# A change to a kernel

A Trainium2 kernel in raw Bass. Each change is traced through the code before it is run; then its result is given, and at the end why.

## The inputs

From the reference program:

~~~python
D_MODEL = 1024
BATCH = 1
SEQ = 512
DEPTH = 2
DEC_BATCH = 8
DEC_SEQ = 4
PAST_LEN = 1024
PAGE_SIZE = 128
M_HEADS = 4
M_HEAD_DIM = D_MODEL // 8
M_WIDTH = M_HEADS * M_HEAD_DIM
CONV_WIDTH = 4
M_CHUNK = 64
A_HEAD_DIM = 64
A_HEADS = (D_MODEL // 2) // A_HEAD_DIM
A_KV_HEADS = A_HEADS // 2
A_GROUP = A_HEADS // A_KV_HEADS
A_WIDTH = A_HEADS * A_HEAD_DIM
A_KV_WIDTH = A_KV_HEADS * A_HEAD_DIM
IDX_HEADS = 8
IDX_DIM = 64
TOPK_MAX = 256
Q_BLOCK = 128
ROPE_THETA = 10000.0
D_FF = ((8 * D_MODEL // 3 + 255) // 256) * 256
NORM_EPS = 1e-6
PROJ_SPLITS = (M_WIDTH, M_WIDTH, M_WIDTH, M_WIDTH, M_HEADS, M_HEADS,
               A_WIDTH, A_KV_WIDTH, A_KV_WIDTH, IDX_HEADS * IDX_DIM, IDX_DIM, IDX_HEADS)
D_IN = sum(PROJ_SPLITS)
MIX_WIDTH = M_WIDTH + A_WIDTH
kernel_name = "hybrid_mlstm_dsa_decoder_step"
_drawn_inputs = setup_inputs
def setup_inputs(seed: int = 0) -> dict:
    key = jax.random.key(seed)
    ks = jax.random.split(key, 24)
    n_pages = PAST_LEN // PAGE_SIZE
    n_used = DEC_BATCH * n_pages
    n_pool = n_used + n_used // 4
    def nrm(k, shape, scale=1.0):
        return scale * jax.random.normal(k, shape, jnp.float32)
    page_table = jax.random.permutation(ks[5], n_pool)[:n_used].reshape(DEC_BATCH, n_pages).astype(jnp.int32)
    b_gate = jnp.concatenate([nrm(ks[13], (DEPTH, M_HEADS), 0.1),
                              3.0 + nrm(ks[14], (DEPTH, M_HEADS), 0.5)], axis=-1)
    return {
        "x_prompt": nrm(ks[0], (BATCH, SEQ, D_MODEL)),
        "x_sample": nrm(ks[1], (DEC_BATCH, DEC_SEQ, D_MODEL)),
        "cache_k": nrm(ks[2], (DEPTH, n_pool, PAGE_SIZE, A_KV_HEADS, A_HEAD_DIM)),
        "cache_v": nrm(ks[3], (DEPTH, n_pool, PAGE_SIZE, A_KV_HEADS, A_HEAD_DIM)),
        "cache_kidx": nrm(ks[4], (DEPTH, n_pool, PAGE_SIZE, IDX_DIM)),
        "page_table": page_table,
        "state_C": nrm(ks[6], (DEPTH, DEC_BATCH, M_HEADS, M_HEAD_DIM, M_HEAD_DIM), 0.1),
        "state_n": nrm(ks[7], (DEPTH, DEC_BATCH, M_HEADS, M_HEAD_DIM), 0.1),
        "state_m": nrm(ks[8], (DEPTH, DEC_BATCH, M_HEADS)),
        "state_conv": nrm(ks[9], (DEPTH, DEC_BATCH, CONV_WIDTH - 1, 2 * M_WIDTH)),
        "g_mix": 1.0 + nrm(ks[10], (DEPTH, D_MODEL), 0.1),
        "w_in": nrm(ks[11], (DEPTH, D_MODEL, D_IN), D_MODEL ** -0.5),
        "conv_w": nrm(ks[12], (DEPTH, CONV_WIDTH, 2 * M_WIDTH), CONV_WIDTH ** -0.5),
        "b_gate": b_gate,
        "g_mout": 1.0 + nrm(ks[15], (DEPTH, M_WIDTH), 0.1),
        "g_q": 1.0 + nrm(ks[16], (DEPTH, A_HEAD_DIM), 0.1),
        "g_k": 1.0 + nrm(ks[17], (DEPTH, A_HEAD_DIM), 0.1),
        "w_out": nrm(ks[18], (DEPTH, MIX_WIDTH, D_MODEL), MIX_WIDTH ** -0.5),
        "g_ffn": 1.0 + nrm(ks[19], (DEPTH, D_MODEL), 0.1),
        "w_gate_up": nrm(ks[20], (DEPTH, D_MODEL, 2 * D_FF), D_MODEL ** -0.5),
        "w_down": nrm(ks[21], (DEPTH, D_FF, D_MODEL), D_FF ** -0.5),
    }
def setup_inputs(seed=0):
    import zlib
    import numpy as np
    out = dict(_drawn_inputs(seed))
    spreads = {}
    factors = {'g_q': 2.869}
    for name, (base, spread) in spreads.items():
        noise = np.random.default_rng([zlib.crc32(name.encode()), seed]).standard_normal(out[name].shape)
        drawn = base * np.exp(spread * noise) if base else spread * noise
        out[name] = __import__('jax').numpy.asarray(drawn.astype(out[name].dtype))
    for name, factor in factors.items():
        out[name] = (out[name] * factor).astype(out[name].dtype)
    return out
~~~

## The kernel

This version passes the check below. Parts that the changes do not touch are left out, as marked.

~~~python
from contextlib import ExitStack
import concourse.bass as bass
from concourse import mybir
F32 = mybir.dt.float32
F32R = mybir.dt.float32r
F16 = mybir.dt.float16
I32 = mybir.dt.int32
ACT = mybir.ActivationFunctionType
ALU = mybir.AluOpType
AX = mybir.AxisListType
P = 128
D = 1024
KT = D // P
SEQ = 512
DB, DT = 8, 4
NS = DB * DT
T = SEQ + NS
HALF = T // 2
# ... lines 19 to 24 left out
MH = 4
KVH, QH, IH, HD = 4, 8, 8, 64
DFF = 2816
FT = DFF // P
EPS = 1e-6
NEG = -1e30
GONE = -3e38
KEYS = PAST + NS
TOPK_P, TOPK_S = 128, 256
QUARTER = PAST // 4
CUT_TESTS = 32
AP_STEPS = 5
HEADS = (0, 2, 1, 3, 4, 6, 5, 7)
CUT_STEPS = (2, 4, 8, 10, 12, 14, 18, 20, 22)
CUT_STATE = len(CUT_STEPS)
CUT_KEYS = CUT_STATE + 9
PICK_STEPS = (3, 7, 13, 17, 23)
# ... lines 42 to 47 stand in the diff
         + [("tok", c, 512) for c in (IQ, AQ, AK, MV, MO)]
         + [("conv", MQ, 512), ("conv", MK, 512)]
         + [("out", 0, 512), ("out", 512, 512)] + [("ffn", 256 * j, 256) for j in range(FT // 2)]
         + [("down", P * j, P) for j in range(KT)])
CONV0 = 1 + 5 * 5
OUT0 = CONV0 + 8
FFN0 = OUT0 + 8
DOWN0 = FFN0 + 2 * FT
SLOTS = {"small": 1, "tok": 5, "conv": 4, "out": 4, "ffn": 4, "down": 1}
EARLY = 3
ROWS_AT, FOLD_AT = 4, (None, 1, 1, 1, 6)
SMALL = [(0, 64, IK), (64, 68, MI), (68, 76, IK + 64), (76, 96, 0), (96, 100, MI + MH)]
ROW_KEY, ROW_IN, ROW_W, ROW_FORGET, NSMALL = 0, 64, 68, 96, 100
# ... lines 61 to 65 left out
CONST = [("ident", P), ("ones", P), ("cos", 160), ("sin", 160), ("bcm", NS), ("blk", DB), ("rep", 2 * P),
         ("sel", MH * P), ("newpen", NS), ("pen0", P)]
# ... lines 68 to 72 left out
def build(nc, A, O):
    ctx = ExitStack()
    with ctx:
# ... lines 76 to 108 left out
        s_sscore = sem("sscore")
# ... lines 110 to 130 left out
        s_conv_silu = sem("conv_silu")
# ... lines 132 to 135 left out
        s_dec_copied = sem("dec_copied")
# ... lines 137 to 154 left out
        s_kicopy = sem("kicopy")
# ... lines 156 to 162 left out
        s_s_dt = sem("s_dt")
# ... lines 164 to 177 left out
        s_pt_copied = sem("pt_copied")
# ... lines 179 to 211 left out
        s_sscore_copied = sem("sscore_copied")
        s_s_small = sem("s_small")
# ... lines 214 to 231 left out
        s_dve_chain = sem("dve_chain")
# ... lines 233 to 238 left out
        x = sb("x", KT * T)
        rawr = sb("rawr", 3 * 576)
# ... lines 241 to 256 left out
        negM = sb("negM", T, MH)
# ... lines 258 to 264 left out
        with ExitStack() as mixing:
            ring, proj, xn, cq, qk2, R4 = (mixing.enter_context(nc.sbuf_tensor(name, [P, cols], F32)) for name, cols in (
                ("ring", 2 * 4096),
                ("proj", 13860),
                ("xn", KT * T),
                ("cq", KT * T),
                ("qk2", KT * T),
                ("R4", 4224)))
        ring_low, h_high, x_high, x_low, w_split_even, w_split_odd = (ctx.enter_context(nc.sbuf_tensor(name, [P, cols], F32R)) for name, cols in (
            ("ring_low", 2 * 4096), ("h_high", 13860), ("x_high", KT * T), ("x_low", KT * T), ("w_split_even", KT * T), ("w_split_odd", 4096)))
        psum = ctx.enter_context(nc.psum_tensor("psum", [P, 8 * 512], F32))
        def ps(bank, n=1):
            return psum[:, 512 * bank:512 * (bank + n)]
        def const(name, rows=P):
            a, n = CAT[name]
            return con[0:rows, a:a + n]
        ident, ones = const("ident"), const("ones")
# ... lines 282 to 286 left out
        sq2v = proj[:, 8720:8720 + KT * T].rearrange("p (k t) -> p k t", k=KT)
        rstd_in, rstd_conv = R4[:, 0:T], x[:, 1024:1024 + T]
        x_spill = nc.dram_tensor("x_spill", (P, KT * T), F32).ap()
# ... lines 290 to 300 left out
        qk = proj[:, 3600:7440].rearrange("p (t h d) -> p t h d", t=5, h=12)
# ... lines 302 to 304 left out
        hid = proj[:, 0:FT * T].rearrange("p (f t) -> p f t", f=FT)
        htok = proj[:, 400:2960].rearrange("p (t h d) -> p t h d", t=5, h=MH)
        kw = xn[:, 0:2560].rearrange("p (t h d) -> p t h d", t=5, h=MH)
        raw = [rawr[:, 576 * (m % 3):576 * (m % 3) + 576] for m in range(8)]
# ... lines 309 to 315 left out
        gr = ([rawr[0:MH, T * r:T * r + T] for r in range(3)]
              + [proj[0:MH, 8720 + T * r:8720 + T * r + T] for r in range(4)])
# ... lines 318 to 320 left out
        rm, ra = pen[0:MH, 0:T], pen[0:MH, T:2 * T]
# ... lines 322 to 342 left out
        sds = small[0:NS, 0:P].rearrange("p (h t) -> p h t", h=MH)
        dec_bc = small[:, 256:288]
# ... lines 345 to 356 left out
        s_pt = [buf.rearrange("p (g c) -> p g c", g=9) for buf in (proj[:, 11824:12976], rawr[:, 0:1152])]
        s_value = (ps(7)[:, 0:256], ps(0)[:, 0:256])
        s_logit = (psum[:, 0:KEYS], psum[:, 3 * 512 - NS:3 * 512 - NS + KEYS])
        small_ss = rawr[:, 1024:1084].rearrange("p (t h) -> p t h", t=5)
# ... lines 361 to 363 left out
        winter = tiny[0:MH, 10:42]
        decT = tiny[0:8, 42:46]
        acol = gcols[:, 0:60].rearrange("p (t q h) -> p t q h", t=5, q=3)
# ... lines 367 to 388 left out
        def sig(f):
            return rawr[:, T * (f % 2):T * (f % 2) + T].rearrange("p (h t) -> p h t", h=2)
# ... lines 391 to 397 left out
        rstd_ffn = pen[:, 0:T]
        hh = h_high[:, 0:FT * T].rearrange("p (f t) -> p f t", f=FT)
        def hid_low(f):
            buf, c = (x_high, T * f) if f < 8 else (x_low, T * (f - 8)) if f < 16 else (w_split_odd, T * (f - 16))
            return buf[:, c:c + T]
# ... lines 403 to 416 left out
        small_slab = rawr[:, 0:KT * NSMALL].rearrange("p (k n) -> p k n", k=KT)
        small_high, small_low = (w_split_odd[:, c:c + KT * NSMALL].rearrange("p (k n) -> p k n", k=KT) for c in (768, 768 + KT * NSMALL))
        small_rows = proj[0:NSMALL, 3600:3600 + T]
# ... lines 420 to 457 left out
        def sync_layer(block, l):
            @block.sync
            def _(sp):
# ... lines 461 to 481 left out
                sp.dma_start(pen[0:MH, 0:2 * T], A["gate_rows"][:, :]).then_inc(s_gate_in, 16)
# ... lines 483 to 515 left out
                sp.dma_start(O["k_p"][lay, 0, :, :, :].rearrange("a (t p) h d -> p (a t) (h d)", p=P), qk[:, 0:4, 8:12, :].rearrange("p t h d -> p t (h d)")).then_inc(s_kv_stored, 16)
                sp.dma_start(O["k_s"][lay, :, :, :, :].rearrange("a b t h d -> (a b t) (h d)"), qk[0:NS, 4, 8:12, :].rearrange("p h d -> p (h d)")).then_inc(s_kv_stored, 16)
# ... lines 518 to 520 left out
                sp.dma_start(negM_rows, negM[:, 0:SEQ]).then_inc(s_negm_bc, 16)
# ... lines 522 to 534 left out
                sp.wait_ge(s_a_s, 4 * QH)
# ... lines 536 to 575 left out
        def pool_layer(block, l):
            @block.gpsimd
            def _(pool):
# ... lines 579 to 665 left out
                pool.wait_ge(s_pv, 4 * QH)
                pool.memset(pen_wide, 0.0)
                pool.memset(kiT[:, :], 0.0).then_inc(s_prepared, 1)
                def mask_keys(h):
                    pool.tensor_tensor(kmask.rearrange("p (b d) -> p b d", b=DB), kw[0:NS, 4, h, :].unsqueeze(1).broadcast_to([NS, DB, P]),
                                       const("blk", NS).unsqueeze(2).broadcast_to([NS, DB, P]), ALU.mult).then_inc(s_kmask_ready, 1)
# ... lines 672 to 674 left out
                pool.wait_ge(s_dec_copied, 1)
                for h in range(MH):
                    pool.tensor_tensor(c0[:, :, h, :], c0[:, :, h, :], dec_bc[:, DB * h:DB * h + DB].unsqueeze(2).broadcast_to([P, DB, P]), ALU.mult)\
# ... lines 678 to 712 left out
        def act_layer(block, l):
            @block.scalar
            def _(act):
                chain = [0]
                def step(ins):
                    chain[0] += 1
                    ins.then_inc(s_act_chain, 1)
                    act.wait_ge(s_act_chain, chain[0])
# ... lines 721 to 745 left out
                def conv_silu(m):
                    act.wait_ge(s_conv_z, m + 1)
                    row, new = conv_row(m), conv_samples(m)
                    act.activation(row[:, 0:SEQ], row[:, 0:SEQ], ACT.Silu)
                    if m < MH:
                        act.wait_ge(s_prepared, 3)
                        act.activation(own_queries(m), new, ACT.Silu)
                    act.activation(row[:, SEQ:T].rearrange("p (b t) -> p b t", b=DB), new, ACT.Silu).then_inc(s_conv_silu, 1)
                def place_history(m):
                    if m == 0:
                        act.wait_ge(s_qk_ready, 1)
                    if m >= 3:
                        act.wait_ge(s_conv_z, m - 2)
# ... lines 759 to 765 stand in the diff
                        act.wait_ge(s_a_max, n + 1)
                        if h == 0 and j >= 2:
# ... lines 768 to 773 stand in the diff
                        act.wait_ge(s_pt_turned, m + 1)
                        if m >= 2:
                            act.wait_ge(s_pv, m - 1)
                        act.activation(a_pt[m % 2][:, 0:w], ps(6)[:, 0:w], ACT.Copy).then_inc(s_pt_copied, 1)
                for k in range(KT):
                    act.wait_ge(s_xn_scaled, k + 1)
                    act.activation(xh[:, k, :], xgv[:, k, :], ACT.Copy).then_inc(s_xn_high, 1)
                    act.activation(sq1v[:, k, :], xv[:, k, :], ACT.Square).then_inc(s_sq1, 1)
                rstd_of(5, s_sum1, s_rstd1, rstd_in.rearrange("p (h t) -> p h t", h=2))
                act.wait_ge(s_rstd_cols, 1)
                act.wait_ge(s_gate_read, 1)
                step(act.activation(gr[2], gr[1], ACT.Abs))
                step(act.activation(gr[2], gr[2], ACT.Exp, scale=-1.0))
                act.activation(gr[2], gr[2], ACT.Ln, bias=1.0).then_inc(s_gate_log, 1)
                token_parts = [[(0, 512, qi[:, :, 0:8, :])],
                               [(256 * a, 256, qk[:, :, 4 * a:4 * a + 4, :].rearrange("p t (c b) d -> p t b c d", c=2)) for a in range(2)],
                               [(0, 256, qk[:, :, 8:12, :]), (256, 256, va)], [(0, 512, mv[:, :, :, 0:P])], [(0, 512, mo)]]
# ... lines 791 to 795 left out
                act.activation(gr[5][:, 0:SEQ], gr[0][:, 0:SEQ], ACT.Exp, bias=negM[:, SEQ - 1:SEQ])
                act.activation(gr[5][:, SEQ:T], gr[5][:, SEQ:T], ACT.Exp)
                act.activation(winter, winter, ACT.Exp).then_inc(s_gate_exps, 1)
# ... lines 799 to 809 left out
                def head_rstd(h0, h1, part):
                    act.wait_ge(s_qk_sums, part)
                    sums = [small_ss[0:rows, t, h0:h1] for rows, t in ((P, slice(0, 4)), (NS, slice(4, 5)))]
                    for v in sums:
                        ins = act.activation(v, v, ACT.Ln, bias=eps[0:v.shape[0], :], scale=1.0 / HD)
                    step(ins)
                    for v in sums:
                        ins = act.activation(v, v, ACT.Exp, scale=-0.5)
                    ins.then_inc(s_qk_rstd, 1)
# ... lines 819 to 823 left out
                head_rstd(0, QH, 1)
# ... lines 825 to 837 left out
                    if n == 19:
                        keep_parts(4)
                def copy_index_keys(b):
                    for hf in range(2):
                        act.wait_ge(s_kiturn, 2 * b + hf + 1)
                        if b >= 2:
                            act.wait_ge(s_sdots, 4 * (b // 2 - 1) + 2 * hf + b % 2 + 1)
                        act.activation(kiTb[:, b % 2, 512 * hf:512 * hf + 512], ps(7)[0:HD, :], ACT.Copy).then_inc(s_kicopy, 1)
                def relu_sample(g):
                    act.wait_ge(s_sdots, 8 * g + 8)
                    if g == 0:
                        act.wait_ge(s_relu_free, 3 * IH)
# ... lines 850 to 858 stand in the diff
                copy_index_keys(5)
                copy_index_keys(6)
                copy_index_keys(7)
                token_tile(4, 4, token_parts[4], ACT.Sigmoid)
                token_slab(4, token_parts[4], ACT.Sigmoid)
                relu_sample(1)
                act.wait_ge(s_snew, 1)
                act.activation(relu_s[:, :, PAST:KEYS], ps(7)[:, 0:64].rearrange("p (g c) -> p g c", g=2), ACT.Relu,
                               scale=HD ** -0.5).then_inc(s_srelu, 1)
                for m in range(3):
                    place_history(m)
                act.wait_ge(s_x_parked, 16)
                for g in range(6):
                    act.wait_ge(s_qt_turned, g + 1)
# ... lines 873 to 882 stand in the diff
                    act.wait_ge(s_c0_turned, g + 1)
# ... lines 884 to 897 stand in the diff
                act.activation(sds.rearrange("p h t -> p (h t)"), sds.rearrange("p h t -> p (h t)"), ACT.Exp).then_inc(s_s_de, 1)
                def head_squares(h, rows, tiles):
                    if rows == P and h >= 2:
                        act.wait_ge(s_head_squared, h - 1)
                    for t in tiles:
                        at = P * (4 * (h % 2) + t if rows == P else 8 + h)
                        ins = act.activation(rawr[0:rows, at:at + P], htok[0:rows, t, h, :], ACT.Square, accum_out=hss[0:rows, t, h:h + 1])
                    ins.then_inc(s_head_squared, 1)
                for n in range(4 * MH):
                    act.wait_ge(s_dtmp_ready, n + 1)
                    d = dtmp[:, n % 2, P * (n % 4):SEQ]
                    act.activation(d, d, ACT.Exp).then_inc(s_dexp, 1)
# ... lines 910 to 928 left out
                def memory_high(h):
                    act.wait_ge(s_mix_turned, h + 1)
                    act.activation(mix_high[:, h, :], ps(2 * (h % 2), 2)[:, 0:T], ACT.Copy).then_inc(s_mix_copied, 1)
# ... lines 932 to 982 left out
        def tensor_layer(block, l):
            @block.tensor
            def _(pe):
# ... lines 986 to 1029 left out
                def conv_tile(m, between=None):
                    n = CONV0 + m
                    high, low = feature_high(m), feature_cols(slab_low(6 + m // 4), m)
                    pe.wait_ge(s_out_free, (tile_unit(4, 1), CONV0)[m] if m < 2 else n - 1)
                    pe.wait_ge(s_w_low, FEAT0 + m + 1)
                    out = ps(2 * (m % 2), 2)
                    for k in range(KT):
                        for q, (w, v) in enumerate(((high, xh), (high, xl), (low, xh))):
                            for hf in range(2):
                                mm = pe.matmul(out[:, 512 * hf:512 * hf + HALF], w[:, k, :], v[:, k, HALF * hf:HALF * hf + HALF],
                                               start=(k == 0 and q == 0), stop=(k == KT - 1 and q == 2))
                        if k == KT - 1:
                            mm.then_inc(s_out_done, 1)
                        if between is not None:
                            between(k)
# ... lines 1045 to 1134 left out
                pe.transpose(ps(7)[0:NS, 60:64], winter, ident[0:MH, 0:MH])
                pe.transpose(ps(7)[0:DB, 64:68], winter.rearrange("p (b t) -> p b t", b=DB)[:, :, 3], ident[0:MH, 0:MH])                  .then_inc(s_small_turned, 1)
# ... lines 1137 to 1173 left out
                def turn_index_keys(b, hf):
                    if hf == 0:
                        pe.wait_ge(ki_in[b], 16 * PAGES)
                    if b >= 1 or hf == 1:
                        pe.wait_ge(s_kicopy, 2 * b + hf)
# ... lines 1179 to 1181 left out
                def index_dots(i, hf):
                    if i == 2 and hf == 0:
                        pe.wait_ge(s_srelu, 1)
                    pe.wait_ge(s_kicopy, 4 * i + 3 + hf)
                    for b in (2 * i, 2 * i + 1):
                        r0 = NS * (b % 4)
                        pe.matmul(ps(5 + hf)[r0:r0 + NS, :], qiTs[:, b, :], kiTb[:, b % 2, 512 * hf:512 * hf + 512],
                                  start=True, stop=True).then_inc(s_sdots, 1)
                fill = ([(3, 6)], [(3, 7)], [(4, 0), (4, 1)], [(4, 2)], [(4, 3)], [(4, 4), (4, 5)], [(4, 6)], [(4, 7)])
                pe.wait_ge(s_relu_done, 3 * IH)
                for b in range(DB):
                    if b % 2 == 0 and b >= 2:
                        index_dots(b // 2 - 1, 0)
                        index_dots(b // 2 - 1, 1)
                    turn_index_keys(b, 0)
                    token_chunk(*fill[b][0], range(0, 2))
                    turn_index_keys(b, 1)
# ... lines 1199 to 1208 stand in the diff
                mm.then_inc(s_snew, 1)
                def turn_pair(g):
                    if g == 0:
                        pe.wait_ge(s_out_free, CONV0)
                        pe.wait_ge(s_qk_ready, 1)
                    if g == 1:
                        pe.wait_ge(s_srelu, 2)
                    if g >= 2:
                        pe.wait_ge(s_qt_copied, g - 1)
                    out = ps(4 + 2 * (g % 2))
                    for t in range(4):
                        cols = slice(P * t, P * t + P)
                        mm = pe.transpose(out[:, cols], qk[:, t, 2 * g:2 * g + 2, :].rearrange("p h d -> p (h d)"), ident)
                    mm.then_inc(s_qt_turned, 1)
                conv_tile(1, lambda k: turn_pair(k) if k < 6 else None)
# ... lines 1224 to 1232 left out
                def add_counts(i, dst):
                    pe.wait_ge(s_sscore_copied, i + 2)
# ... lines 1235 to 1238 left out
                def prompt_step(n):
                    if n == 0:
                        pe.wait_ge(s_sscore_copied, 1)
                    if n < 4 * QH and n % 2 == 0:
# ... lines 1243 to 1246 left out
                        for i in (n, n + 1):
                            j, h = i // QH, HEADS[i % QH]
# ... lines 1249 to 1252 left out
                    if 0 <= m < 4 * QH:
                        j, h = m // QH, HEADS[m % QH]
                        pe.wait_ge(s_pt_copied, m + 1)
# ... lines 1256 to 1262 left out
                    if 0 <= m < 4 * QH:
                        pe.wait_ge(s_a_p, m + 1)
                        if m >= 1:
                            pe.wait_ge(s_pt_copied, m)
                        for s in range(m // QH + 1):
# ... lines 1268 to 1270 left out
                for m in range(2, 8):
                    conv_tile(m, lambda k: prompt_step(AP_STEPS * (m - 2) + after[k]) if k in after else None)
# ... lines 1273 to 1281 left out
                s0 = SEQ
# ... lines 1283 to 1298 left out
                                       start=(b == 0), stop=(b == DB - 1))
                    mm.then_inc(s_cq_done, 1)
                pe.wait_ge(s_c0_in, 16 * DB)
                pe.wait_ge(s_out_free, OUT0 - 1)
                for g in range(9):
                    if g < 8:
                        turn_states(g)
                    if g < 5:
                        prompt_step(AP_REST + g)
                    if g >= 1:
                        state_queries(g - 1)
                    if g >= 4:
                        turn_keys_back(g - 4)
# ... lines 1312 to 1331 stand in the diff
                pe.wait_ge(s_prepared, 1)
                for h in range(MH):
                    mm = pe.matmul(ps(4, 2)[0:NS, 256 * h:256 * h + P + 1], sds[:, h, :], mv[0:NS, 4, h, :], start=True, stop=True)
                mm.then_inc(s_s_num, 1)
                pe.wait_ge(s_s_num_read, 1)
                pe.matmul(ps(5)[0:DB, :], const("blk", NS), kw[0:NS, 4, :, :].rearrange("p h d -> p (h d)"), start=True, stop=True)\
                  .then_inc(s_n_sum, 1)
                def update_memories(h):
                    pe.wait_ge(s_kmask_ready, h + 1)
                    if h >= 1:
                        pe.wait_ge(s_c_new, h)
                    for hf in range(2):
                        mm = pe.matmul(ps(6 + hf), mv[0:NS, 4, h, 0:P], kmask[:, 512 * hf:512 * hf + 512], start=True, stop=True)
# ... lines 1345 to 1374 left out
                for i in range(4):
                    pe.transpose(ps(6)[:, NS * i:NS * i + NS], qk[0:NS, 4, 2 * i:2 * i + 2, :].rearrange("p h d -> p (h d)"), ident[0:NS, 0:NS])
                for p in range(2):
                    mm = pe.transpose(ps(7)[:, NS * p:NS * p + NS], qk[0:NS, 4, 8 + 2 * p:10 + 2 * p, :].rearrange("p h d -> p (h d)"), ident[0:NS, 0:NS])
                mm.then_inc(s_s_turned, 1)
                def turn_out(j):
                    if j >= 2:
                        pe.wait_ge(s_a_copied, j - 1)
                    for f in range(4):
                        mm = pe.transpose(ps(4 + j % 2)[:, P * f:P * f + P], qk[:, j, 2 * f:2 * f + 2, :].rearrange("p h d -> p (h d)"), ident)
# ... lines 1385 to 1404 left out
                def turn_keys(i, hf):
                    for u in range(2):
# ... lines 1407 to 1409 left out
                        for p in range(2):
# ... lines 1411 to 1416 left out
                            if n in CUT_TURNS:
                                add_counts(CUT_KEYS + CUT_TURNS.index(n), ps(7))
# ... lines 1419 to 1496 left out
        def vector_layer(block, l):
            @block.vector
            def _(dve):
                chain = [0]
                def step(ins):
                    chain[0] += 1
                    ins.then_inc(s_dve_chain, 1)
                    dve.wait_ge(s_dve_chain, chain[0])
# ... lines 1505 to 1512 left out
                dve.tensor_tensor(xsv, xv[:, :, SEQ:T], vT[:, 32:32 + KT].unsqueeze(2).broadcast_to([P, KT, NS]), ALU.mult)
# ... lines 1514 to 1524 left out
                dve.tensor_scalar(gr[0], small_rows[ROW_IN:ROW_IN + MH, :], bias_in, None, ALU.add)
                dve.tensor_scalar(gr[1], small_rows[ROW_FORGET:ROW_FORGET + MH, :], bias_forget, None, ALU.add).then_inc(s_gate_read, 1)
# ... lines 1527 to 1533 left out
                dve.tensor_tensor(wx.rearrange("p (b h t) -> p b h t", b=DB, h=IH),
                                  const("rep", NS).rearrange("p (b h t) -> p b h t", b=DB, h=IH),
                                  w_sample.unsqueeze(1).unsqueeze(3).broadcast_to([NS, DB, IH, DT]),
                                  ALU.mult).then_inc(s_w_spread, 1)
                def rope(buf, h0, nh, tmp):
                    for tiles, r in ((slice(0, 4), P), (slice(4, 5), NS)):
                        nt = 4 if r == P else 1
                        a = buf[0:r, tiles, h0:h0 + nh, 0:32]
                        b = buf[0:r, tiles, h0:h0 + nh, 32:64]
                        cos, sin = (const(n, r).rearrange("p (t d) -> p t d", t=5)[:, tiles, :].unsqueeze(2).broadcast_to([r, nt, nh, 32])
                                    for n in ("cos", "sin"))
                        n = nt * nh * 32
                        as_, bs = (tmp[0:r, i * n:(i + 1) * n].rearrange("p (t h d) -> p t h d", t=nt, h=nh) for i in range(2))
                        dve.tensor_tensor(as_, a, sin, ALU.mult)
                        step(dve.tensor_tensor(bs, b, sin, ALU.mult))
                        dve.tensor_tensor(a, a, cos, ALU.mult)
                        step(dve.tensor_tensor(b, b, cos, ALU.mult))
                        dve.tensor_tensor(a, a, bs, ALU.subtract)
                        ins = dve.tensor_tensor(b, b, as_, ALU.add)
                        if r == P:
                            step(ins)
                    return ins
# ... lines 1556 to 1558 left out
                step(dve.tensor_tensor_scan(gr[2], rm, gr[1], 0.0, ALU.mult, ALU.add))
                step(dve.tensor_tensor(gr[0], gr[0], gr[2], ALU.subtract))
                step(dve.tensor_copy(gr[1], gr[0]))
                def seqs(row):
                    return row[:, SEQ:T].rearrange("p (b t) -> p b t", b=DB)
                first = seqs(gr[1])[:, :, 0]
                step(dve.tensor_tensor(first, first, m0T, ALU.max))
                step(dve.tensor_tensor_scan(gr[3], ra, gr[1], 0.0, ALU.add, ALU.max))
                dve.tensor_tensor(gr[6], gr[2], gr[3], ALU.add)
                step(dve.tensor_scalar(negM[:, :], gr[3], -1.0, None, ALU.mult))
                dve.tensor_copy(mrow[:, 0:1], gr[6][:, SEQ - 1:SEQ])
                dve.tensor_copy(mrow[:, 1:9], seqs(gr[6])[:, :, 3])
                dve.tensor_tensor(winter.rearrange("p (b t) -> p b t", b=DB), seqs(negM[:, :]),
                                  m0T.unsqueeze(2).broadcast_to([MH, DB, DT]), ALU.add)
                dve.tensor_tensor(seqs(gr[5]), seqs(gr[0]),
                                  seqs(negM[:, :])[:, :, 3].unsqueeze(2).broadcast_to([MH, DB, DT]), ALU.add).then_inc(s_gate_rows_ready, 1)
# ... lines 1575 to 1577 left out
                step(rope(qi, 0, 9, R4))
# ... lines 1579 to 1583 left out
                dve.tensor_scalar(acol[:, 0:4, 2, :], acol[:, 0:4, 2, :], P ** -0.5, None, ALU.mult)
                dve.tensor_scalar(acol[0:NS, 4, 2, :], acol[0:NS, 4, 2, :], P ** -0.5, None, ALU.mult).then_inc(s_gate_cols_ready, 1)
                def sum_heads(h0, h1, out):
                    nh = h1 - h0
                    dve.wait_ge(s_out_free, out)
                    for t, (_, r) in enumerate(TILES):
                        sq = rawr[0:r, 0:HD * nh].rearrange("p (h d) -> p h d", h=nh)
                        step(dve.tensor_tensor(sq, qk[0:r, t, h0:h1, :], qk[0:r, t, h0:h1, :], ALU.mult))
                        ins = dve.tensor_reduce(small_ss[0:r, t, h0:h1], sq, AX.X, ALU.add)
                        if r == P:
                            step(ins)
                    ins.then_inc(s_qk_sums, 1)
                def scale_heads(h0, h1, part):
                    nh = h1 - h0
                    gain = gqk[:, 0:HD] if h0 == 0 else gqk[:, HD:2 * HD]
                    dve.wait_ge(s_qk_rstd, part)
                    for t, (_, r) in enumerate(TILES):
                        heads = qk[0:r, t, h0:h1, :]
                        step(dve.tensor_tensor(heads, heads, small_ss[0:r, t, h0:h1].unsqueeze(2).broadcast_to([r, nh, HD]), ALU.mult))
                        ins = dve.tensor_tensor(heads, heads, gain[0:r, :].unsqueeze(1).broadcast_to([r, nh, HD]), ALU.mult)
# ... lines 1604 to 1611 stand in the diff
                    step(dve.match_replace(scores, m8, scores, GONE))
                for n in range(3 * IH):
                    j, h = n // IH + 1, n % IH
                    dve.wait_ge(s_relu_done, n + 1)
                    acc = penv[:, j - 1, 0:(j + 1) * P]
                    part = relu_p[:, n % 2, 0:(j + 1) * P]
                    if h == 0:
                        ins = dve.tensor_scalar(acc, part, wP[:, j, h:h + 1], None, ALU.mult)
                    else:
# ... lines 1621 to 1626 stand in the diff
                        pick_round(1)
                def picked(j):
                    scores = penv[:, j - 1, 0:(j + 1) * P]
                    step(dve.tensor_scalar(scores, scores, GONE / 2, NEG, ALU.is_gt, ALU.mult))
                def pick_row(j):
                    dve.wait_ge(s_masked, j)
                    for _ in range(4 if j == 1 else TOPK_P // 8):
                        pick_round(j)
                    picked(j)
                sum_heads(QH, QH + KVH, 1 + 5 * 3)
                pick_row(1)
                scale_heads(QH, QH + KVH, 2)
                step(rope(qk, QH, KVH, rawr))
# ... lines 1640 to 1646 left out
                def count_keys(op, out, column, then=None):
                    ins = dve.tensor_scalar(out[:, :], quart[:, :], cut, 0.0, op, ALU.add, accum_out=counts[:, column:column + 1])
                    if then is not None:
                        ins.then_inc(then, 1)
                def read_sample_scores():
# ... lines 1652 to 1655 left out
                    dve.tensor_tensor(quart[P - NS:P, QUARTER:QUARTER + NS], ps(5)[P - NS:P, 0:NS], new_pen[P - NS:P, :], ALU.add)\
                       .then_inc(s_sscore_copied, 1)
                    dve.wait_ge(s_sscore_copied, 1)
                    count_keys(ALU.is_ge, ranks, 0, s_sscore_copied)
                def test_cut(i, total):
# ... lines 1661 to 1665 left out
                    if i + 1 < CUT_TESTS:
                        count_keys(ALU.is_ge, ranks, 0, s_sscore_copied)
                    else:
                        count_keys(ALU.is_gt, ranks, 0)
                        count_keys(ALU.is_equal, flags, 1, s_sscore_copied)
                def keep_above():
                    dve.wait_ge(s_sscore_copied, CUT_TESTS + 2)
                    dve.tensor_tensor_scan(ranks, ones[:, 0:1].broadcast_to([P, QUARTER + NS]), flags, 0.0, ALU.mult, ALU.add)
                    dve.wait_ge(s_sscore, CUT_TESTS + 2)
                    dve.tensor_scalar(room, ps(7)[:, 511:512], -1.0, float(TOPK_S), ALU.mult, ALU.add).then_inc(s_sscore_copied, 1)
                    dve.wait_ge(s_sscore_copied, CUT_TESTS + 3)
                    step(dve.scalar_tensor_tensor(out=ranks, in0=ranks, scalar=room, in1=flags, op0=ALU.is_le, op1=ALU.mult))
                    step(dve.scalar_tensor_tensor(out=quart[:, :], in0=quart[:, :], scalar=cut, in1=ranks, op0=ALU.is_gt, op1=ALU.add))
# ... lines 1679 to 1683 left out
                def taps(m, js):
                    row, r_ = conv_row(m), raw[m]
                    if js[0] == 0:
# ... lines 1687 to 1692 left out
                        dve.tensor_tensor(hist[:, :, 3:7], out[:, 512 + SEQ - HALF:512 + HALF].rearrange("p (b c) -> p b c", b=DB),
                                          rstd_conv[:, SEQ:T].rearrange("p (b c) -> p b c", b=DB), ALU.mult).then_inc(s_out_free, 1)
                        dve.wait_ge(s_out_free, CONV0 + m + 1)
                    for j in js:
# ... lines 1697 to 1699 left out
                        else:
                            ins = dve.scalar_tensor_tensor(out=row, in0=r_[:, j:j + CONV_ROW], scalar=w, in1=row, op0=ALU.mult, op1=ALU.add)
# ... lines 1702 to 1705 left out
                def prompt_max(n):
                    if n < 4 * QH:
                        j, h = n // QH, n % QH
# ... lines 1709 to 1712 left out
                        mask = const("pen0") if j == 0 else penv[:, j - 1, 0:w]
                        step(dve.tensor_tensor_reduce(a_score[:, n % 3, 0:w], ps(4 + n % 2)[:, 0:w], mask, 1.0, GONE, ALU.add, ALU.max,
# ... lines 1715 to 1717 left out
                def prompt_row(n):
                    m = n + 1 - AP_LAG
                    if m >= QH and m % QH == 0:
                        j = m // QH - 1
                        dve.wait_ge(s_pv, QH * (j + 1))
                        dve.wait_ge(s_a_p, QH * (j + 1))
                        step(dve.reciprocal(a_sum[:, j % 2, :], a_sum[:, j % 2, :]))
                        dve.tensor_tensor(qk[:, j, 0:QH, :], ps(7).rearrange("p (h d) -> p h d", h=QH),
                                          a_sum[:, j % 2, :].unsqueeze(2).broadcast_to([P, QH, HD]), ALU.mult).then_inc(s_a_tok, 1)
# ... lines 1727 to 1730 left out
                for m in range(2, 8):
                    for i in range(AP_STEPS):
                        prompt_max(AP_STEPS * (m - 2) + i)
                        prompt_row(AP_STEPS * (m - 2) + i)
                        if AP_STEPS * (m - 2) + i in CUT_STEPS:
                            test_cut(CUT_STEPS.index(AP_STEPS * (m - 2) + i), ps(4 + (AP_STEPS * (m - 2) + i) % 2))
                        if AP_STEPS * (m - 2) + i in PICK_STEPS:
                            pick_round(3)
                            pick_round(3)
                            if AP_STEPS * (m - 2) + i == PICK_STEPS[-1]:
# ... lines 1741 to 1746 left out
                prompt_max(AP_REST)
                prompt_max(AP_REST + 1)
                test_cut(CUT_STATE, ps(3))
                taps(7, (2, 3))
                for i in range(1, 4):
                    test_cut(CUT_STATE + i, ps(3))
                prompt_row(AP_REST + 4)
                def columns(t, rows, q):
                    return acol[0:rows, t, q, :]
                for t, (_, r) in enumerate(TILES):
                    dve.wait_ge(s_ktok_turned, t + 1)
                    if t == 0:
                        dve.wait_ge(s_out_done, OUT0)
# ... lines 1760 to 1772 stand in the diff
                step(dve.tensor_tensor(nqm, ps(7)[0:NS, 0:NS].rearrange("p (h b) -> p h b", h=MH),
                                       const("blk", NS).unsqueeze(1).broadcast_to([NS, MH, DB]), ALU.mult))
                step(dve.tensor_reduce(den[0:NS, 4, :], nqm, AX.X, ALU.add))
                step(dve.tensor_tensor(den[0:NS, 4, :], den[0:NS, 4, :], wi, ALU.mult))
                dve.wait_ge(s_cq_done, 8)
                dve.wait_ge(s_kv_stored, 16 * 6)
                step(dve.tensor_tensor(htok[0:NS, 4, :, :], ps(2)[0:NS, :].rearrange("p (h d) -> p h d", h=MH),
                                       wi.unsqueeze(2).broadcast_to([NS, MH, P]), ALU.mult))
                dve.wait_ge(s_s_num, 1)
                num_s = ps(4, 2)[0:NS, :].rearrange("p (h c) -> p h c", h=MH)
                step(dve.tensor_tensor(den[0:NS, 4, :], den[0:NS, 4, :], num_s[:, :, P], ALU.add))
                dve.tensor_tensor(htok[0:NS, 4, :, :], htok[0:NS, 4, :, :], num_s[:, :, 0:P], ALU.add).then_inc(s_s_num_read, 1)
# ... lines 1785 to 1788 left out
                dve.tensor_tensor(nr, nr, ps(5)[0:DB, :].rearrange("p (h d) -> p h d", h=MH), ALU.add).then_inc(s_n_new, 1)
                def add_memories(h):
                    dve.wait_ge(s_c_decayed, h + 1)
                    dve.wait_ge(s_u_sum, h + 1)
                    dve.tensor_tensor(c0[:, :, h, :], c0[:, :, h, :], ps(6, 2).rearrange("p (b d) -> p b d", b=DB), ALU.add).then_inc(s_c_new, 1)
                def decays(n):
# ... lines 1795 to 1799 left out
                    dve.tensor_scalar(dtmp[:, n % 2, P * s:SEQ], negb[:, h, P * s:SEQ], acol[:, s, 0, h:h + 1], 0.0,
                                      ALU.add, ALU.min).then_inc(s_dtmp_ready, 1)
                def values(h):
# ... lines 1803 to 1807 left out
                    step(dve.tensor_tensor(d, d, acol[:, 0:4, 1, h], ALU.max))
# ... lines 1809 to 1844 left out
                for h in range(QH):
# ... lines 1846 to 1857 left out
                def memory_low(h):
                    dve.wait_ge(s_mix_copied, h + 1)
                    dve.tensor_tensor(mix_low[:, h, :], ps(2 * (h % 2), 2)[:, 0:T], mix_high[:, h, :].bitcast(F32), ALU.subtract).then_inc(s_mix_low, 1)
# ... lines 1861 to 1877 left out
                for i in range(CUT_KEYS, CUT_TESTS):
# ... lines 1879 to 1890 left out
                def sample_part(h):
                    p, src, dst = h // 4, HD * (h // 2 % 2), HD * (h % 2)
                    whole = ps(1)[src:src + HD, :].rearrange("p (g q b c) -> p g q b c", g=2, q=2, b=4)[:, :, p, :, DT * h:DT * h + DT]
                    high, low = (buf[dst:dst + HD, 4 + h // 2, SEQ:T].rearrange("p (g b t) -> p g b t", g=2, b=4) for buf in (mix_high, mix_low))
                    return whole, high, low
                for h in range(QH):
# ... lines 1897 to 1899 left out
                for h in range(QH):
# ... lines 1901 to 1917 left out
                for m in range(KT):
                    v = xv[:, m, :].rearrange("p (h t) -> p h t", h=2)
                    dve.tensor_tensor(v, v, halves(OUT0 + m), ALU.add).then_inc(s_out_free, 1)
# ... lines 1921 to 1951 left out
                def add_down(m):
                    v = xv[:, m, :].rearrange("p (h t) -> p h t", h=2)
                    dve.tensor_tensor(v, v, halves(DOWN0 + m), ALU.add).then_inc(s_out_free, 1)
# ... lines 1955 to 1969 left out
        with nc.Block() as block:
# ... lines 1971 to 1996 left out
            def _(dve):
                dve.memset(eps[:, :], EPS)
                for k in range(KT):
                    dve.wait_ge(s_x_turned, k + 1)
                    dve.tensor_copy(xv[:, k, :], ps(2 * (k % 4), 2)[:, 0:T]).then_inc(s_x_copied, 1)
# ... lines 2002 to 2050 left out
_OUTS = [("y_p", (1, SEQ, D)), ("y_s", (DB, DT, D)),
         ("k_p", (DEPTH, 1, SEQ, KVH, HD)), ("v_p", (DEPTH, 1, SEQ, KVH, HD)), ("kidx_p", (DEPTH, 1, SEQ, HD)),
         ("C_p", (DEPTH, 1, MH, P, P)), ("n_p", (DEPTH, 1, MH, P)), ("m_p", (DEPTH, 1, MH)), ("conv_p", (DEPTH, 1, 3, 1024)),
         ("k_s", (DEPTH, DB, DT, KVH, HD)), ("v_s", (DEPTH, DB, DT, KVH, HD)), ("kidx_s", (DEPTH, DB, DT, HD)),
# ... lines 2055 to 2057 left out
def _constants():
# ... lines 2059 to 2079 left out
    put("sel", (np.arange(MH)[:, None] == np.arange(MH * P)[None, :] // P).astype(np.float32))
    put("pen0", np.where(np.arange(P)[None, :] <= np.arange(P)[:, None], 0.0, NEG))
    rows = np.zeros((MH, 2 * T), np.float32)
    rows[:, 0:T] = 1.0
    rows[:, SEQ:T:DT] = 0.0
    rows[:, T + SEQ::DT] = GONE
    return c, rows
def kernel(**inputs):
# ... lines 2088 to 2092 left out
    for n in ("cache_k", "cache_v"):
        data[n] = data[n].reshape(DEPTH * POOL, PAGE, KVH * HD)
# ... lines 2095 to 2105 left out
~~~

## The check

Each version is built for the chip and then run in the instruction-level simulator with its race detector on. The run must end, and the outputs must be finite and agree with the reference within bounds. A version can fail by a data race, a semaphore race, a deadlock, NaN or inf, wrong values, a read of memory that it has not written, or a refusal by the build. The simulator fills memory that was never written with NaN and refuses most reads of bytes that still belong to an earlier tile.

## Change 1, to the kernel above

~~~diff
--- before.py
+++ after.py
@@ -42,6 +42,7 @@
 CUT_TURNS = (1, 2, 3, 5, 6, 7, 9, 11, 13, 15, 17, 19, 21, 23, 25)
 AP_REST = 6 * AP_STEPS
 AP_LAG = 3
+SILU_STEP = 4 * AP_STEPS
 TILES = [(0, P), (P, P), (2 * P, P), (3 * P, P), (SEQ, NS)]
 MQ, MK, MV, MO, MI, AQ, AK, IQ, IK = 0, 512, 1024, 1536, 2048, 2056, 2568, 3080, 3592
 SLABS = ([("small", 0, 100)]
@@ -759,7 +760,7 @@
                         act.wait_ge(s_conv_done, m - 2)
                     hist = raw[m][:, 3 + SEQ:571].rearrange("p (b c) -> p b c", b=DB)
                     act.activation(hist[:, :, 0:3], convst[:, 24 * m:24 * m + 24].rearrange("p (b j) -> p b j", b=DB), ACT.Copy).then_inc(s_hist, 1)
-                def prompt_probs(n):
+                def prompt_exp(n):
                     if n < 4 * QH:
                         j, h = n // QH, HEADS[n % QH]
                         w = (j + 1) * P
@@ -768,6 +769,7 @@
                             act.wait_ge(s_a_tok, j - 1)
                         act.activation(a_score[:, n % 3, 0:w], a_score[:, n % 3, 0:w], ACT.Exp, bias=a_neg[:, n % 4:n % 4 + 1],
                                        scale=HD ** -0.5, accum_out=a_sum[:, j % 2, h:h + 1]).then_inc(s_a_p, 1)
+                def prompt_copy(n):
                     m = n - (AP_LAG - 1)
                     if 0 <= m < 4 * QH:
                         w = (m // QH + 1) * P
@@ -850,9 +852,9 @@
                     act.activation(relu_s[:, g, 0:PAST], ps(5, 2), ACT.Relu, scale=HD ** -0.5).then_inc(s_srelu, 1)
                 copy_index_keys(0)
                 copy_index_keys(1)
-                head_rstd(QH, QH + KVH, 2)
                 token_slab(3, token_parts[3])
                 copy_index_keys(2)
+                head_rstd(QH, QH + KVH, 2)
                 copy_index_keys(3)
                 copy_index_keys(4)
                 relu_sample(0)
@@ -873,10 +875,16 @@
                     act.activation(qT[:, g, :] if g < 4 else kT2[:, g - 4, :], ps(4 + 2 * (g % 2)), ACT.Copy).then_inc(s_qt_copied, 1)
                 for m in range(2, 8):
                     for n in range(AP_STEPS * (m - 2), AP_STEPS * (m - 1)):
-                        prompt_probs(n)
-                        if n == AP_STEPS * 4:
-                            for i in range(4):
-                                conv_silu(i)
+                        if n != SILU_STEP + 1:
+                            prompt_exp(n)
+                            prompt_copy(n)
+                        else:
+                            conv_silu(0)
+                            conv_silu(1)
+                            prompt_copy(n)
+                            conv_silu(2)
+                            conv_silu(3)
+                            prompt_exp(n)
                     if m < 7:
                         place_history(m + 1)
                 def copy_states(g):
@@ -884,14 +892,13 @@
                     if g >= 2:
                         act.wait_ge(s_cq_done, g - 1)
                     act.activation(ct[:, g % 2, :], ps(g % 2), ACT.Copy).then_inc(s_c0_copied, 1)
-                for g in range(4):
-                    prompt_probs(AP_REST + g)
+                for g in range(8):
+                    if g < 4:
+                        prompt_exp(AP_REST + g)
+                        prompt_copy(AP_REST + g)
                     copy_states(g)
-                copy_states(4)
-                for m in range(4, 8):
-                    conv_silu(m)
-                for g in range(5, 8):
-                    copy_states(g)
+                    for m in ((), (4,), (5, 6), (7,))[g] if g < 4 else ():
+                        conv_silu(m)
                 act.wait_ge(s_tail_turned, 1)
                 act.activation(tail_rows, ps(0, 2)[0:27, :], ACT.Copy).then_inc(s_tail_copied, 1)
                 act.wait_ge(s_s_dt, 1)
@@ -1199,10 +1206,9 @@
                     token_chunk(*fill[b][0], range(2, 4))
                     if len(fill[b]) > 1:
                         token_chunk(*fill[b][1])
-                conv_tile(0)
                 index_dots(3, 0)
                 index_dots(3, 1)
-                pe.wait_ge(s_kicopy, 16)
+                conv_tile(0)
                 for b in range(DB):
                     r0 = NS * (b % 4)
                     mm = pe.matmul(ps(7)[r0:r0 + NS, NS * (b // 4):NS * (b // 4) + NS], qiTs[:, b, :], kiTs, start=True, stop=True)
@@ -1312,20 +1318,24 @@
                     if g == 0:
                         pe.wait_ge(s_out_free, OUT0)
                     add_counts(CUT_STATE + g, ps(3))
+                    if g == 6:
+                        pe.wait_ge(s_pt_copied, 4 * QH)
+                        for h in range(MH):
+                            sel = const("sel", MH)[:, P * h:P * h + P]
+                            pe.matmul(ps(6)[0:NS, P + NS * h:P + NS * h + NS], sel[:, 0:NS], negM[:, s0:T], start=True, stop=True)
+                            mm = pe.matmul(ps(6)[:, 2 * P + DB * h:2 * P + DB * h + DB], sel,
+                                           winter.rearrange("p (b t) -> p b t", b=DB)[:, :, 3], start=True, stop=True)
+                        mm.then_inc(s_s_small, 1)
                 pe.wait_ge(s_conv_done, 8)
                 for m in range(8):
                     mm = pe.transpose(ps(0, 2)[0:27, P * m:P * m + P], tails[:, 27 * m:27 * m + 27], ident)
                 mm.then_inc(s_tail_turned, 1)
                 pe.wait_ge(s_a_tok, 4)
-                pe.wait_ge(s_sscore_copied, CUT_KEYS + 2)
+                pe.wait_ge(s_dec_copied, 1)
                 for h in range(MH):
                     q, k = conv_row(h)[:, s0:T], conv_row(MH + h)[:, s0:T]
                     pe.matmul(ps(7)[0:NS, DB * h:DB * h + DB], q, vT[:, 48 + h:80:MH], start=True, stop=True)
-                    pe.matmul(ps(3)[0:NS, NS * h:NS * h + NS], k, q, start=True, stop=True)
-                    sel = const("sel", MH)[:, P * h:P * h + P]
-                    pe.matmul(ps(3)[0:NS, P + NS * h:P + NS * h + NS], sel[:, 0:NS], negM[:, s0:T], start=True, stop=True)
-                    mm = pe.matmul(ps(3)[:, 2 * P + DB * h:2 * P + DB * h + DB], sel,
-                                   winter.rearrange("p (b t) -> p b t", b=DB)[:, :, 3], start=True, stop=True)
+                    mm = pe.matmul(ps(6)[0:NS, NS * h:NS * h + NS], k, q, start=True, stop=True)
                 mm.then_inc(s_s_small, 1)
                 pe.wait_ge(s_ktok_copied, 5)
                 pe.wait_ge(s_s_sd, 1)
@@ -1604,8 +1614,7 @@
                     step(ins)
                 sum_heads(0, QH, 1 + 5 * 2)
                 scale_heads(0, QH, 1)
-                for h0 in (0, 4):
-                    step(rope(qk, h0, 4, rawr))
+                step(rope(qk, 0, 4, rawr))
                 def pick_round(j):
                     scores = penv[:, j - 1, 0:(j + 1) * P]
                     step(dve.max(m8, scores))
@@ -1621,6 +1630,8 @@
                         ins = dve.scalar_tensor_tensor(out=acc, in0=part, scalar=wP[:, j, h:h + 1], in1=acc, op0=ALU.mult, op1=ALU.add)
                     ins.then_inc(s_relu_free, 1)
                     dve.wait_ge(s_relu_free, n + 1)
+                    if n in (1, 3):
+                        step(rope(qk, 4 + (n - 1), 2, rawr))
                     if n == 12:
                         dve.wait_ge(s_masked, 1)
                     if n >= 12:
@@ -1760,13 +1771,15 @@
                     dve.tensor_tensor(kw[0:r, t, :, :], ps(4 + t % 2)[0:r, :].rearrange("p (h d) -> p h d", h=MH),
                                       columns(t, r, 2).unsqueeze(2).broadcast_to([r, MH, P]), ALU.mult).then_inc(s_ktok_copied, 1)
                     test_cut(CUT_STATE + 4 + t, ps(3))
-                dve.wait_ge(s_s_small, 1)
-                for h in range(MH):
-                    ins = dve.tensor_scalar(sds[:, h, :], ps(3)[0:NS, P + NS * h:P + NS * h + NS], acol[0:NS, 4, 0, h:h + 1], 0.0, ALU.add, ALU.min)
-                ins.then_inc(s_s_dt, 1)
-                dve.tensor_copy(dec_bc, ps(3)[:, 2 * P:2 * P + NS]).then_inc(s_dec_copied, 1)
+                    if t == 3:
+                        dve.wait_ge(s_s_small, 1)
+                        for h in range(MH):
+                            ins = dve.tensor_scalar(sds[:, h, :], ps(6)[0:NS, P + NS * h:P + NS * h + NS], acol[0:NS, 4, 0, h:h + 1], 0.0, ALU.add, ALU.min)
+                        ins.then_inc(s_s_dt, 1)
+                        dve.tensor_copy(dec_bc, ps(6)[:, 2 * P:2 * P + NS]).then_inc(s_dec_copied, 1)
                 dve.wait_ge(s_s_de, 1)
-                step(dve.scalar_tensor_tensor(out=sds, in0=sds, scalar=P ** -0.5, in1=ps(3)[0:NS, 0:P].rearrange("p (h t) -> p h t", h=MH), op0=ALU.mult, op1=ALU.mult))
+                dve.wait_ge(s_s_small, 2)
+                step(dve.scalar_tensor_tensor(out=sds, in0=sds, scalar=P ** -0.5, in1=ps(6)[0:NS, 0:P].rearrange("p (h t) -> p h t", h=MH), op0=ALU.mult, op1=ALU.mult))
                 dve.tensor_tensor(sds, sds, const("bcm", NS).unsqueeze(1).broadcast_to([NS, MH, NS]), ALU.mult).then_inc(s_s_sd, 1)
                 wi = gcols[0:NS, 60:64]
                 nqm = R4[0:NS, 0:NS].rearrange("p (h b) -> p h b", h=MH)
~~~

### Trace

**1. Hunks in order.**
- `SILU_STEP = 20`.
- ACT: `prompt_probs` splits into `prompt_exp` (`a_score`, `s_a_p`) and `prompt_copy` (`ps(6)` to `a_pt`, `s_pt_copied`).
- ACT: `head_rstd(QH, ...)` moves behind `copy_index_keys(2)`.
- ACT: `conv_silu(0..3)` moves from after step 20 into step 21, around `prompt_copy(21)`.
- ACT: `conv_silu(4..7)` moves into state steps 1 to 3.
- PE: `conv_tile(0)` goes behind `index_dots(3, *)`; the wait on `s_kicopy` 16 is removed.
- PE: the `sel` products move to state step g=6, into `ps(6)` columns 128 to 287, with a first `s_s_small`. The k·q product moves to `ps(6)` columns 0 to 127. The wait on `s_sscore_copied` 20 becomes `s_dec_copied` 1.
- DVE: rope of query heads 4 to 7 moves into the relu loop.
- DVE: `sds` and `dec_bc` move to tile t=3; a wait on `s_s_small` 2 is added.

**2. Step 21 on ACT.** Is each copy still made once, and does the inversion close a loop? For n=21 the order is silu 0, silu 1, `prompt_copy(21)` (m=19), silu 2, silu 3, `prompt_exp(21)`. The copy waits for `s_pt_turned` 20. That transposition needs exponentials only through index 19, since PE waits `s_a_p, m + 1` = 20, and `prompt_exp(20)` has already run. `s_pv` 18 needs at most copy 17, also earlier. Silus 0 to 3 previously also stood between exponentials 20 and 21, so `s_conv_z` 4 depends on no new exponential. All 32 copies remain: m=n-2 runs from n=2 to n=33. No cycle.

**3. `head_rstd` later.** `copy_index_keys(2)` waits for `s_sdots` 1 and 3. PE supplies four through `index_dots(0, 0)` and `(0, 1)`, which need `s_kicopy` 3 and 4 from copies 0 and 1. It also needs `s_kiturn` 5 and 6 from PE's key turns, in between token chunks whose internals are left out. On the printed lines, only DVE's `scale_heads(..., 2)` waits for `s_qk_rstd` 2, and copy 2 has no printed need of what follows it. The chain counter is built in trace order, so the moved `step` keeps correct numbers.

**4. `conv_tile(0)` and the removed wait.** What protects `ps(7)` from the new-key products? `index_dots(3, 1)` itself does `pe.wait_ge(s_kicopy, 4 * i + 3 + hf)` = 16, and `index_dots(3, 0)` waits 15. Both now precede the products on PE, so all sixteen copies out of `ps(7)` are complete. The dots write banks 5 and 6, the convolution banks 0 and 1. ACT reaches copy 7 without needing `conv_tile(0)`; its later `s_snew` wait follows `token_slab(4)`, which is what can free the convolution's output. The order closes.

**5. Rope.** n=1 gives `rope(qk, 4, 2)`, n=3 gives `rope(qk, 6, 2)`: with the first call, heads 0 to 7 once each. Scratch is 2·4·2·32 = 512 columns of `rawr`, against 1024 earlier. Could ACT's relu output overlap it? The definition of `relu_p` is left out. In the earlier code rope in `rawr` also preceded the loop, and the printed DVE code gives ACT no ordinary signal between them. `small_ss` starts at column 1024, beyond the scratch. The consumer `turn_pair(0)` waits for `s_qk_ready`; its increment is left out, though the loop precedes the key rope on the same engine. Each call ends in `step`, so the next DVE access waits for its completion.

**6. Earlier `conv_silu(4..7)`.** ACT at g=1 waits for `s_conv_z` 5, at g=3 for 8. The eighth follows DVE's `taps(7, (2, 3))`, placed behind `prompt_max(31)` and `test_cut(9)`. The latter needs only PE's g=0 `add_counts`. PE's g=1 needs `s_c0_copied` 1, already given by ACT's g=0. `copy_states(2)` needs `s_cq_done` 1, from PE's g=1. ACT's g=3 copy m=31 needs `prompt_step(33)`, at PE's g=3. That step needs `s_a_p` 32, given in ACT's g=1 before silu 4. Nothing waits backwards.

**7. `ps(6)` at g=6.** Who still reads the bank? The transposed probabilities, until `s_pt_copied` 32, and the new `pe.wait_ge(s_pt_copied, 4 * QH)` waits for exactly that total. ACT gives it in its g=3. Steps g=7 and 8 use key banks 4 and 5 (DVE reads `ps(4 + t % 2)`), states 0 and 1, queries bank 2, counts bank 3. Operands: `winter` was already transposed by PE behind its exponential, and `negM` precedes that exponential through `s_gate_rows_ready`. Each product has `start=True` on its own columns. By the Trainium skill's PSUM page, `first_mm` clears bits across the bank but not data, so neighbours survive. Legal shapes: K=4, outputs 32×32 and 128×8.

**8. DVE at t=3.** It waits for `s_s_small` 1, after `test_cut(16)`. PE's g=6 needs cut results only through `test_cut(14)` (t=1), so no cycle arises. PE's g=8 count for test 17 needs test 16, which was issued before the wait.

**9. Does an earlier `s_dec_copied` let Pool decay `c0` too soon?** Pool multiplies `c0` in place right after that signal, while `turn_states(g)` reads the state through g=7. DVE at t=3 has waited `s_ktok_turned` 4, signalled by `turn_keys_back(3)` in g=7, after `turn_states(7)` in the same iteration. The Trainium skill's TensorE page states that MATMULs start and complete in program order, transposes being MATMULs. So all state reads are over; `state_queries` works on ACT's `ct` copies (`s_c0_copied`). At t=2 the wait on `s_ktok_turned` would not have covered `turn_states(7)`; at t=3 it does.

**10. Second batch.** PE writes `ps(6)` columns 0 to 127 only after `s_dec_copied` 1, the last DVE read of the first batch, so no collision in that bank. `ps(7)` is held by `s_a_tok` 4. The removed wait covered `test_cut(17)` reading `ps(3)`, where nothing is written now; later PE work passes `s_s_sd` 1, which DVE gives after that test. DVE waits `s_s_small` 2 before reading k·q and, later, `ps(7)`. `update_memories` rewrites banks 6 and 7 only beyond `s_s_sd` and `s_s_num_read`. The two increments come from one engine, in order, the second behind a signal that depends on the first.

**11. Earlier writes to `small`.** `sds` and `dec_bc` are written one tile sooner. Between the old and new place stand only tile 4's scale into `kw` and `test_cut(17)`; the cut's buffers are partly left out. ACT's exponential waits for `s_s_dt`, and DVE waits for `s_s_de` before reading back.

**12. Weighing.** No printed line yields a fault. The riskiest new access is Pool's earlier in-place decay of `c0`, closed by `dve.wait_ge(s_ktok_turned, t + 1)` at t=3. The remaining doubt lies in omitted aliases of `rawr` and `small`. The forecast is a pass.

Verdict before the run: it passes the check (chance of passing: 84 in 100).

### Result

The version passed the check.

## Why change 1 passed

A near version failed with a data race:

~~~text
PsumBankConflict: PSUM bank conflict (core 0): DVE READ(psum) and the earlier PE WRITE(psum) both use PSUM bank 3, partitions 0-31, and nothing orders them: the earlier instruction is PE instruction #1521 and engine DVE is only synchronized with PE instructions through #1513.
Prior Instruction I-6704 :  PE Matmult out=[dt.float32@psum_set+1816:[[4096, 128], [1, 8]]] in=[dt.float32@tiny_set+13:[[64, 4], [4, 8]], dt.float32@con_set+1256:[[1544, 4], [1, 128]]] start_tensor_calc=True stop_tensor_calc=True tile_size=(32, 128) tile_position=(0, 0)  update:S[s_small]++1
[cut]
~~~

From that version to this one:

~~~diff
--- before.py
+++ after.py
@@ -1320,8 +1320,9 @@
                     add_counts(CUT_STATE + g, ps(3))
                     if g == 6:
+                        pe.wait_ge(s_pt_copied, 4 * QH)
                         for h in range(MH):
                             sel = const("sel", MH)[:, P * h:P * h + P]
-                            pe.matmul(ps(3)[0:NS, P + NS * h:P + NS * h + NS], sel[:, 0:NS], negM[:, s0:T], start=True, stop=True)
-                            mm = pe.matmul(ps(3)[:, 2 * P + DB * h:2 * P + DB * h + DB], sel,
+                            pe.matmul(ps(6)[0:NS, P + NS * h:P + NS * h + NS], sel[:, 0:NS], negM[:, s0:T], start=True, stop=True)
+                            mm = pe.matmul(ps(6)[:, 2 * P + DB * h:2 * P + DB * h + DB], sel,
                                            winter.rearrange("p (b t) -> p b t", b=DB)[:, :, 3], start=True, stop=True)
                         mm.then_inc(s_s_small, 1)
@@ -1331,8 +1332,9 @@
                 mm.then_inc(s_tail_turned, 1)
                 pe.wait_ge(s_a_tok, 4)
+                pe.wait_ge(s_dec_copied, 1)
                 for h in range(MH):
                     q, k = conv_row(h)[:, s0:T], conv_row(MH + h)[:, s0:T]
                     pe.matmul(ps(7)[0:NS, DB * h:DB * h + DB], q, vT[:, 48 + h:80:MH], start=True, stop=True)
-                    mm = pe.matmul(ps(3)[0:NS, NS * h:NS * h + NS], k, q, start=True, stop=True)
+                    mm = pe.matmul(ps(6)[0:NS, NS * h:NS * h + NS], k, q, start=True, stop=True)
                 mm.then_inc(s_s_small, 1)
                 pe.wait_ge(s_ktok_copied, 5)
@@ -1773,10 +1775,10 @@
                         dve.wait_ge(s_s_small, 1)
                         for h in range(MH):
-                            ins = dve.tensor_scalar(sds[:, h, :], ps(3)[0:NS, P + NS * h:P + NS * h + NS], acol[0:NS, 4, 0, h:h + 1], 0.0, ALU.add, ALU.min)
+                            ins = dve.tensor_scalar(sds[:, h, :], ps(6)[0:NS, P + NS * h:P + NS * h + NS], acol[0:NS, 4, 0, h:h + 1], 0.0, ALU.add, ALU.min)
                         ins.then_inc(s_s_dt, 1)
-                        dve.tensor_copy(dec_bc, ps(3)[:, 2 * P:2 * P + NS]).then_inc(s_dec_copied, 1)
+                        dve.tensor_copy(dec_bc, ps(6)[:, 2 * P:2 * P + NS]).then_inc(s_dec_copied, 1)
                 dve.wait_ge(s_s_de, 1)
                 dve.wait_ge(s_s_small, 2)
-                step(dve.scalar_tensor_tensor(out=sds, in0=sds, scalar=P ** -0.5, in1=ps(3)[0:NS, 0:P].rearrange("p (h t) -> p h t", h=MH), op0=ALU.mult, op1=ALU.mult))
+                step(dve.scalar_tensor_tensor(out=sds, in0=sds, scalar=P ** -0.5, in1=ps(6)[0:NS, 0:P].rearrange("p (h t) -> p h t", h=MH), op0=ALU.mult, op1=ALU.mult))
                 dve.tensor_tensor(sds, sds, const("bcm", NS).unsqueeze(1).broadcast_to([NS, MH, NS]), ALU.mult).then_inc(s_s_sd, 1)
                 wi = gcols[0:NS, 60:64]
~~~

The moved `sel` products are safe because they now write a bank that the cut search does not use. In state step g=6, `add_counts(CUT_STATE + g, ps(3))` leaves the total for test 15 in bank 3, and DVE reads it in `test_cut(CUT_STATE + 4 + t, ps(3))` at t=2.

The near version put the eight `sel` products into `ps(3)` directly behind that count. The named write, at psum+1816, is 3·512+280: the h=3 `winter` product, #1521. DVE is synchronized through #1513, eight instructions earlier, so likely through the count itself. The read is likely `test_cut(15)`; the message does not name it. A wait for that count does not cover products issued after it.

Different columns do not help. The message treats bank and partitions as the unit, as does the Trainium skill's PSUM page, which asks for guarding by bank × quadrant.

The original kernel wrote these products to bank 3 only behind `pe.wait_ge(s_sscore_copied, CUT_KEYS + 2)`, 20, reached after test 17. Here `ps(6)` is cleared of its last reader by `pe.wait_ge(s_pt_copied, 4 * QH)`, 32. The second batch in that bank waits for `pe.wait_ge(s_dec_copied, 1)`, DVE's last read of the first.

On a chip. No chip run of this version is shown, and a pass in the simulator leaves that open.

The trace in hindsight. The forecast was right. Steps 7 and 10 decided it: products in bank 6 after 32 copies, counts alone in bank 3, the second batch behind `s_dec_copied`. Recounted: test 15 raises `s_sscore_copied` to 18, the value `add_counts(16)` waits for, so the count itself never meets the read.

Step 5 leaned on the omitted `relu_p` and on the earlier code, step 11 on omitted cut buffers; the pass settles both for the simulator. The trace called Pool's decay the riskiest access; the fault that the near run reports is the bank sharing, which this version does not have. Step 9's remark on t=2 is not run.

To carry over. When PE products move up between a count and the DVE read of that count, check the whole PSUM bank and partitions, not the columns: for instance use another bank with its last reader waited for, keep the wait behind that read, or have DVE wait for the products before that read.
